# A change to a kernel

A Trainium2 kernel in Tile. Each change is traced through the code before it is run; then its result is given, and at the end why.

## The reference

~~~python
import jax, jax.numpy as jnp
from jax import lax
import numpy as np
D_MODEL = 2048
BATCH = 1
SEQ = 512
DEPTH = 1
HEAD_DIM = 128
N_HEADS_A = D_MODEL // 256
N_KV_A = max(1, N_HEADS_A // 4)
N_HEADS_B = D_MODEL // 256
GRID_W = 64
NA_ROWS = 8
NA_COLS = 16
Q_BLOCK = 128
ROPE_THETA = 10000.0
ROPE_AXIS_DIM = HEAD_DIM // 2
D_FF = -(-(8 * D_MODEL) // (3 * 256)) * 256
NORM_EPS = 1e-6
IN_SPLITS = (
    N_HEADS_A * HEAD_DIM,
    N_KV_A * HEAD_DIM,
    N_KV_A * HEAD_DIM,
    N_HEADS_B * HEAD_DIM,
    N_HEADS_B * HEAD_DIM,
    N_HEADS_B * HEAD_DIM,
    D_MODEL,
    D_MODEL,
)
D_IN = sum(IN_SPLITS)
kernel_name = "hybrid_gqa_natten_gated_encoder_block"
def rms_norm(x, w):
    xf = x.astype(jnp.float32)
    y = xf * lax.rsqrt(jnp.mean(xf * xf, axis=-1, keepdims=True) + NORM_EPS)
    return (y * w.astype(jnp.float32)).astype(x.dtype)
def axial_rope_tables(S):
    t = jnp.arange(S, dtype=jnp.int32)
    row = (t // GRID_W).astype(jnp.float32)
    col = (t % GRID_W).astype(jnp.float32)
    inv = ROPE_THETA ** (-jnp.arange(0, ROPE_AXIS_DIM, 2, dtype=jnp.float32) / ROPE_AXIS_DIM)
    ang = jnp.concatenate([row[:, None] * inv[None], col[:, None] * inv[None]], axis=-1)
    return jnp.cos(ang), jnp.sin(ang)
def apply_rope(x, cos, sin):
    xf = x.astype(jnp.float32).reshape(*x.shape[:-1], HEAD_DIM // 2, 2)
    x0, x1 = xf[..., 0], xf[..., 1]
    c = cos[None, :, None, :]
    s = sin[None, :, None, :]
    out = jnp.stack([x0 * c - x1 * s, x0 * s + x1 * c], axis=-1)
    return out.reshape(x.shape).astype(x.dtype)
def global_gqa(q, k, v):
    B, S, HQ, hd = q.shape
    KVH = k.shape[2]
    G = HQ // KVH
    nb = S // Q_BLOCK
    scale = hd ** -0.5
    qb = q.reshape(B, nb, Q_BLOCK, KVH, G, hd).transpose(1, 0, 2, 3, 4, 5)
    def one_block(qblk):
        s = jnp.einsum('bqkgd,bskd->bkgqs', qblk, k).astype(jnp.float32) * scale
        p = jax.nn.softmax(s, axis=-1).astype(v.dtype)
        return jnp.einsum('bkgqs,bskd->bqkgd', p, v)
    o = lax.map(one_block, qb)
    return o.transpose(1, 0, 2, 3, 4, 5).reshape(B, S, HQ * hd)
def neighbourhood_attention(q, k, v, rpb):
    B, S, H, hd = q.shape
    rows = S // GRID_W
    kr = min(NA_ROWS, rows)
    nk = kr * NA_COLS
    nb = S // Q_BLOCK
    scale = hd ** -0.5
    t = jnp.arange(S, dtype=jnp.int32)
    r = t // GRID_W
    col = t % GRID_W
    rs = jnp.clip(r - kr // 2, 0, rows - kr)
    cs = jnp.clip(col - NA_COLS // 2, 0, GRID_W - NA_COLS)
    key_r = rs[:, None, None] + jnp.arange(kr, dtype=jnp.int32)[None, :, None]
    key_c = cs[:, None, None] + jnp.arange(NA_COLS, dtype=jnp.int32)[None, None, :]
    shape3 = (S, kr, NA_COLS)
    idx = (key_r * GRID_W + key_c).reshape(nb, Q_BLOCK, nk)
    rel_r = jnp.broadcast_to(key_r - r[:, None, None] + (NA_ROWS - 1), shape3).reshape(nb, Q_BLOCK, nk)
    rel_c = jnp.broadcast_to(key_c - col[:, None, None] + (NA_COLS - 1), shape3).reshape(nb, Q_BLOCK, nk)
    qb = q.reshape(B, nb, Q_BLOCK, H, hd).transpose(1, 0, 2, 3, 4)
    def one_block(args):
        qblk, ib, rr, rc = args
        kb = k[:, ib]
        vb = v[:, ib]
        bias = rpb[:, rr, rc].astype(jnp.float32)
        s = jnp.einsum('bqhd,bqnhd->bhqn', qblk, kb).astype(jnp.float32) * scale + bias[None]
        p = jax.nn.softmax(s, axis=-1).astype(v.dtype)
        return jnp.einsum('bhqn,bqnhd->bqhd', p, vb)
    o = lax.map(one_block, (qb, idx, rel_r, rel_c))
    return o.transpose(1, 0, 2, 3, 4).reshape(B, S, H * hd)
def setup_inputs(seed: int = 0) -> dict:
    key = jax.random.key(seed)
    ks = jax.random.split(key, 20)
    f32 = jnp.float32
    D = D_MODEL
    def w(k, shape, fan_in):
        return jax.random.normal(k, shape, f32) * (fan_in ** -0.5)
    def gain(k, shape):
        return 1.0 + 0.05 * jax.random.normal(k, shape, f32)
    return {
        "x": jax.random.normal(ks[0], (BATCH, SEQ, D), f32),
        "c": jax.random.normal(ks[1], (BATCH, D), f32),
        "w_ada": w(ks[2], (DEPTH, D, 6 * D), D) * 0.5,
        "b_ada": 0.02 * jax.random.normal(ks[3], (DEPTH, 6 * D), f32),
        "norm1_w": gain(ks[4], (DEPTH, D)),
        "w_in": w(ks[5], (DEPTH, D, D_IN), D),
        "q_norm_w": gain(ks[6], (DEPTH, HEAD_DIM)),
        "k_norm_w": gain(ks[7], (DEPTH, HEAD_DIM)),
        "nat_rpb": 0.1 * jax.random.normal(ks[8], (DEPTH, N_HEADS_B, 2 * NA_ROWS - 1, 2 * NA_COLS - 1), f32),
        "w_oa": w(ks[9], (DEPTH, N_HEADS_A * HEAD_DIM, D), N_HEADS_A * HEAD_DIM),
        "w_ob": w(ks[10], (DEPTH, N_HEADS_B * HEAD_DIM, D), N_HEADS_B * HEAD_DIM),
        "w_out": w(ks[11], (DEPTH, D, D), D),
        "norm2_w": gain(ks[12], (DEPTH, D)),
        "w_ffn_gate": w(ks[13], (DEPTH, D, D_FF), D),
        "w_ffn_up": w(ks[14], (DEPTH, D, D_FF), D),
        "w_ffn_down": w(ks[15], (DEPTH, D_FF, D), D_FF),
        "final_w": gain(ks[16], (D,)),
    }
def reference(x, c, w_ada, b_ada, norm1_w, w_in, q_norm_w, k_norm_w, nat_rpb,
              w_oa, w_ob, w_out, norm2_w, w_ffn_gate, w_ffn_up, w_ffn_down, final_w):
    B, S, D = x.shape
    cos, sin = axial_rope_tables(S)
    offs = np.cumsum(IN_SPLITS)[:-1].tolist()
    c_act = jax.nn.silu(c)
    for l in range(DEPTH):
        mod = c_act @ w_ada[l] + b_ada[l]
        sh1, sc1, g1, sh2, sc2, g2 = [m[:, None, :] for m in jnp.split(mod, 6, axis=-1)]
        h = rms_norm(x, norm1_w[l]) * (1.0 + sc1) + sh1
        proj = h @ w_in[l]
        qa, ka, va, qb, kb, vb, ga, gb = jnp.split(proj, offs, axis=-1)
        qa = qa.reshape(B, S, N_HEADS_A, HEAD_DIM)
        ka = ka.reshape(B, S, N_KV_A, HEAD_DIM)
        va = va.reshape(B, S, N_KV_A, HEAD_DIM)
        qa = apply_rope(rms_norm(qa, q_norm_w[l]), cos, sin)
        ka = apply_rope(rms_norm(ka, k_norm_w[l]), cos, sin)
        ya = global_gqa(qa, ka, va)
        yb = neighbourhood_attention(
            qb.reshape(B, S, N_HEADS_B, HEAD_DIM),
            kb.reshape(B, S, N_HEADS_B, HEAD_DIM),
            vb.reshape(B, S, N_HEADS_B, HEAD_DIM),
            nat_rpb[l])
        merged = jax.nn.sigmoid(ga) * (ya @ w_oa[l]) + jax.nn.sigmoid(gb) * (yb @ w_ob[l])
        x = x + g1 * (merged @ w_out[l])
        h2 = rms_norm(x, norm2_w[l]) * (1.0 + sc2) + sh2
        ff = (jax.nn.silu(h2 @ w_ffn_gate[l]) * (h2 @ w_ffn_up[l])) @ w_ffn_down[l]
        x = x + g2 * ff
    return rms_norm(x, final_w)
_drawn_inputs = setup_inputs
def setup_inputs(seed=0):
    import zlib
    import numpy as np
    out = dict(_drawn_inputs(seed))
    spreads = {}
    factors = {'b_ada': 3.074,
     'norm1_w': 8.0,
     'q_norm_w': 8.0,
     'k_norm_w': 8.0,
     'nat_rpb': 8.0,
     'norm2_w': 3.782}
    for name, (base, spread) in spreads.items():
        noise = np.random.default_rng([zlib.crc32(name.encode()), seed]).standard_normal(out[name].shape)
        drawn = base * np.exp(spread * noise) if base else spread * noise
        out[name] = __import__('jax').numpy.asarray(drawn.astype(out[name].dtype))
    for name, factor in factors.items():
        out[name] = (out[name] * factor).astype(out[name].dtype)
    return out
~~~

## The kernel

This version passes the check below. Parts that the changes do not touch are left out, as marked.

~~~python
import itertools
from contextlib import ExitStack
import numpy as np
import concourse.bass as bass
import concourse.tile as tile
from concourse import mybir
from concourse._compat import with_exitstack
from concourse.masks import make_identity
F32 = mybir.dt.float32
F32R = mybir.dt.float32r
AF = mybir.ActivationFunctionType
ALU = mybir.AluOpType
AX = mybir.AxisListType
P = 128
D = 2048
T = 512
NT = T // P
KT = D // P
HD = 128
GRID_W = 64
ROWS = T // GRID_W
WIN = 16
HALF = WIN // 2
DFF = 5632
FT = DFF // P
EPS = 1e-6
SCALE = HD ** -0.5
NEG = -1.0e30
QA, KA, VA, QB, KB, VB, GA, GB = 0, 1024, 1280, 1536, 2560, 3584, 4608, 6656
RPB_R, RPB_C = 2 * ROWS - 1, 2 * WIN - 1
TB_PAD = 240
TB_LEN = 945
TB_RUN = 720
def token_order(a):
    n, d = a.shape
    return np.ascontiguousarray(a.reshape(ROWS, GRID_W, d).transpose(1, 0, 2)).reshape(n, d)
def grid_order(a):
    n, d = a.shape
    return np.ascontiguousarray(a.reshape(GRID_W, ROWS, d).transpose(1, 0, 2)).reshape(n, d)
SLICES = [(0, 1), (1, 2)] + [(k, k + 2) for k in range(2, KT, 2)]
# ... lines 41 to 52 left out
def window_masks():
    def block(i, b0, b1):
        m = np.full((P, (b1 - b0) * P), NEG, np.float32)
        for p in range(P):
            col = i * WIN + p // ROWS
            cs = min(max(col - HALF, 0), GRID_W - WIN)
            for kc in range((i + b0) * WIN, (i + b1) * WIN):
                if cs <= kc < cs + WIN:
                    o = (kc - (i + b0) * WIN) * ROWS
                    m[p, o:o + ROWS] = 0.0
        return m
    return np.concatenate([block(1, -1, 2), block(0, 0, 2), block(NT - 1, -1, 1)], axis=1)
@with_exitstack
def encoder_block(ctx: ExitStack, tc, xp, c, w_ada, b_ada, norm1_w, w_in, q_norm_w, k_norm_w, tb,
                  w_oa, w_ob, w_out, norm2_w, w_gate, w_up, w_down, final_w, rope, wmask, out):
    nc = tc.nc
    V, S, G = nc.vector, nc.scalar, nc.gpsimd
    const = ctx.enter_context(tc.tile_pool(name="const", bufs=1))
    small = ctx.enter_context(tc.tile_pool(name="small", bufs=4))
    ps = ctx.enter_context(tc.tile_pool(name="ps", bufs=1, space=bass.MemoryType.PSUM))
    edge = ctx.enter_context(tc.tile_pool(name="edge", bufs=1, side="right"))
    edge.tile([P, 56], F32, name="edge")
    wp = tc.alloc_tile_pool(name="wp", bufs=3, side="right")
    io = tc.alloc_tile_pool(name="io", bufs=3, side="right")
    wbufs = {"raw": 4, "w": 3, "pad": 0, "at": 0}
    def wtile(tag, at=None):
        at = wbufs["at"] if at is None else at
        return wp.tile([P, 1024 + wbufs["pad"]], F32R, tag=tag, name=tag, bufs=wbufs["w"])[:, at:at + 1024]
    dram = ctx.enter_context(tc.tile_pool(name="dram", bufs=1, space=bass.MemoryType.DRAM))
    def bank(tag):
        return ps.tile([P, 512], F32, tag=tag, name=tag, bufs={"mm": 4, "S": 2, "T": 1, "Y": 1}[tag])
    const.tile([P, 32], F32, name="left_edge")
    ident = const.tile([P, P], F32, name="ident")
    make_identity(nc, ident)
    ones = const.tile([P, P], F32, name="ones")
    V.memset(ones, 1.0)
    ones_r = const.tile([P, P], F32R, name="ones_r")
    V.tensor_copy(ones_r, ones)
    def split(hi, lo, src, eng=V):
        S.activation(hi, src, AF.Copy)
        eng.tensor_sub(lo, src, hi)
    def pair(pool, tag, width, bufs):
        return (pool.tile([P, width], F32R, tag=tag + "h", name=tag + "h", bufs=bufs),
                pool.tile([P, width], F32R, tag=tag + "l", name=tag + "l", bufs=bufs))
    def mm3(o, lh, ll, rh, rl, start, stop, **kw):
        nc.tensor.matmul(o, lh, rh, start=start, stop=False, **kw)
        nc.tensor.matmul(o, lh, rl, start=False, stop=False, **kw)
        nc.tensor.matmul(o, ll, rh, start=False, stop=stop, **kw)
    def unit(w, k0, nk, c0, ncol):
        raw = wp.tile([P, 1024], F32, tag="raw", name="raw", bufs=wbufs["raw"])
        r3 = raw[:, :nk * ncol].rearrange("p (k n) -> p k n", k=nk)
        nc.sync.dma_start(r3, w[k0 * P:(k0 + nk) * P, c0:c0 + ncol].rearrange("(k p) n -> p k n", p=P))
        return raw[:, :nk * ncol], r3
    def wsplit(w, k0, nk, c0, ncol, eng=V):
        raw, _ = unit(w, k0, nk, c0, ncol)
        hi, lo = wtile("whi"), wtile("wlo")
        split(hi[:, :nk * ncol], lo[:, :nk * ncol], raw, eng)
        v = lambda t: t[:, :nk * ncol].rearrange("p (k n) -> p k n", k=nk)
        return v(hi), v(lo)
    bg = []
    later = []
    def pump():
        while later:
            later.pop(0)()
        if bg:
            try:
                next(bg[0])
            except StopIteration:
                bg.pop(0)
                pump()
    def form1(ws, c0, g, xs, banks, evac, eng=V):
        nk = 8 // g
        n = len(xs)
        for k0 in range(0, n, nk):
            m = min(nk, n - k0)
            for w, bs in zip(ws, banks):
                hi, lo = wsplit(w, k0, m, c0, g * P, eng)
                for kk in range(m):
                    xh, xl = xs[k0 + kk]
                    for j in range(g):
                        sl = slice(j * P, (j + 1) * P)
                        mm3(bs[j], hi[:, kk, sl], lo[:, kk, sl], xh, xl, k0 + kk == 0, k0 + kk == n - 1)
                pump()
        for wi, bs in enumerate(banks):
            for j in range(g):
                evac(wi, j, bs[j])
    def form2(w, c0, xs, evac, r0=0, eng=V, tiles=range(NT)):
        n = len(xs)
        banks = {i: bank("mm") for i in tiles}
        for k0 in range(0, n, 2):
            m = min(2, n - k0)
            hi, lo = wsplit(w, r0 + k0, m, c0, 512, eng)
            for kk in range(m):
                xh, xl = xs[k0 + kk]
                for i in tiles:
                    sl = slice(i * P, (i + 1) * P)
                    mm3(banks[i], xh[:, sl], xl[:, sl], hi[:, kk], lo[:, kk], k0 + kk == 0, k0 + kk == n - 1)
            pump()
        for i in tiles:
            evac(i, banks[i])
    def rsqrt_mean(ssq, n, width):
        ms = small.tile([P, 24], F32, tag="ms", name="ms")[:, :width]
        r = small.tile([P, 24], F32, tag="rr", name="rr")[:, :width]
        t = small.tile([P, 24], F32, tag="rt", name="rt")[:, :width]
        V.tensor_scalar(ms, ssq, 1.0 / n, EPS, op0=ALU.mult, op1=ALU.add)
        S.activation(t, ms, AF.Sqrt)
        V.reciprocal(r, t)
        V.tensor_mul(t, r, r)
        V.tensor_mul(t, t, ms)
        V.tensor_scalar(t, t, -0.5, 1.5, op0=ALU.mult, op1=ALU.add)
        V.tensor_mul(r, r, t)
        return r
    def square(src, acc):
        junk = io.tile([P, 512], F32, tag="io", name="junk")
        S.activation(junk, src, AF.Square, accum_out=acc)
    def row_rstd(acc):
        ssq = small.tile([P, 1], F32, tag="ssq", name="ssq")
        V.reduce_sum(ssq, acc, axis=AX.X)
        return rsqrt_mean(ssq, D, 1)
    vrow = io.tile([P, 512], F32, tag="io", name="vrow")[:112, :P]
# ... lines 173 to 180 left out
    vec = const.tile([P, 112], F32, name="vec")
    V.tensor_copy(vec, vps[:, :112])
    cact = const.tile([P, KT], F32, name="cact")
# ... lines 184 to 186 left out
    s1 = const.tile([P, KT], F32, name="s1")
    t1 = const.tile([P, KT], F32, name="t1")
    s2 = const.tile([P, KT], F32, name="s2")
    t2 = const.tile([P, KT], F32, name="t2")
    accp = io
    def ada_units(cols, w, pool=None):
        nj = len(cols)
        nk = 1024 // (nj * w)
        for k0 in range(0, KT, nk):
            raw = (pool or wp).tile([P, 1024], F32, tag="raw", name="raw", bufs=5 if pool else wbufs["raw"])
            r4 = raw.rearrange("p (k c n) -> p k c n", k=nk, c=nj)
            for j, col in enumerate(cols):
                src = w_ada[k0 * P:(k0 + nk) * P, col:col + w]
                nc.sync.dma_start(r4[:, :, j], src.rearrange("(k p) n -> p k n", p=P))
            yield [(k0 + e, raw[:, e * nj * w:(e + 1) * nj * w]) for e in range(nk)]
    def ada_acc(cols, w, bias, pool=None):
        acc = accp.tile([P, 512], F32, tag="acc", name="acc", bufs=2)[:, :len(cols) * w]
        if bias:
            G.memset(acc, 0.0)
            nc.sync.dma_start(acc[0:1, :], b_ada[:, cols[0]:cols[0] + w])
        for parts in ada_units(cols, w, pool):
            for k, part in parts:
                if k == 0 and not bias:
                    V.tensor_scalar(acc, part, cact[:, k:k + 1], None, op0=ALU.mult)
                else:
                    V.scalar_tensor_tensor(acc, part, cact[:, k:k + 1], acc, op0=ALU.mult, op1=ALU.add)
            yield None
        yield acc
    def ada_done(y, k0, n, s, b_s, nw, t, b_t):
        sl = slice(k0, k0 + n)
        V.tensor_add(s[:, sl], y[:, :n], b_s[:, sl])
        V.tensor_add(t[:, sl], y[:, n:2 * n], b_t[:, sl])
        V.scalar_tensor_tensor(s[:, sl], s[:, sl], 1.0, nw[:, sl], op0=ALU.add, op1=ALU.mult)
    def ada_mod(sh, sc, k0, n, to, pool=None):
        for acc in ada_acc((sc + k0 * P, sh + k0 * P), n * P, False, pool):
            if acc is None:
                yield
        with tc.high_priority():
            y = bank("Y")
            for j in range(2 * n):
                nc.tensor.matmul(y[:, j:j + 1], acc[:, j * P:(j + 1) * P], ones[:, 0:1], start=True, stop=True)
            ada_done(y, k0, n, *to)
        yield
    def ada_gate(col, q, dst):
        for acc in ada_acc((col + q * 512,), 512, True):
            if acc is None:
                yield
        hi, lo = (io.tile([P, 512], F32R, tag="io", name="ada_s") for _ in range(2))
        split(hi, lo, acc)
        y = bank("Y")
        nc.tensor.matmul(y, ones_r, hi, start=True, stop=False)
        nc.tensor.matmul(y, ones_r, lo, start=False, stop=True)
        o = io.tile([P, 512], F32, tag="io", name="ada_o")
        V.tensor_copy(o[0:1, :], y[0:1, :])
        nc.sync.dma_start(dst[q], o[0:1, :])
        yield
    def rows(dst, src):
        for q in range(4):
            nc.sync.dma_start(dst[:, q * 512:(q + 1) * 512], src[q].partition_broadcast(P).rearrange("p o d -> p (o d)"))
    p_h = tc.alloc_tile_pool(name="p_h", bufs=1, side="left")
    xt = [[p_h.tile([P, 512], F32, tag=f"h{4 * q + i}h", name=f"xt{i}{q}") for q in range(4)]
          for i in range(NT)]
    p_q = tc.alloc_tile_pool(name="p_q", bufs=1, side="left")
    st = lambda dt: p_q.tile([P, 512], dt, tag="st", name="st", bufs=2 * NT)
    q_acc = [st(F32) for _ in range(NT)]
    rp = p_q.tile([P, NT, 2, HD], F32, name="rp")
    p_x = tc.alloc_tile_pool(name="p_x", bufs=1, side="right")
    g_acc = [p_x.tile([P, T], F32, name=f"g_acc{j}") for j in range(12)]
    ssq = p_x.tile([P, 64], F32, name="ssqx")[:, :NT]
    for i in range(NT):
        acc = small.tile([P, 4], F32, tag="acc4", name="acc4")
        bn = small.tile([P, 2, 6], F32, tag="bn", name="bn")
        mv = small.tile([P, 2], F32, tag="mv", name="mv")
# ... lines 260 to 270 left out
    xnT = [p_h.tile([P, T], F32, tag=f"h{k}l", name=f"xnT{k}") for k in range(KT)]
# ... lines 272 to 283 left out
    sg_a = [dram.tile([P, T], F32, name=f"sga{j}") for j in range(KT)]
    sg_b = [dram.tile([P, T], F32, name=f"sgb{j}") for j in range(KT)]
# ... lines 286 to 288 left out
    hT = []
# ... lines 290 to 302 left out
    def features(k0, k1):
        with tc.high_priority():
            for k in range(k0, k1):
                hf = io.tile([P, T], F32, tag="io", name="hf")
                S.activation(hf, xnT[k], AF.Identity, scale=s1[:, k:k + 1], bias=t1[:, k:k + 1])
                hT.append(pair(p_h, f"h{k}", T, 1))
                split(*hT[k], hf)
    A_ENDS, B_ENDS = (0, 1, 2, 4, 8, 12, 16), (0, 2, 6, 10, 14, 16)
    GROUPS = ((QA, q_acc, A_ENDS), (GA, g_acc[:4], A_ENDS), (GA + 512, g_acc[4:8], B_ENDS), (GA + 1024, g_acc[8:], B_ENDS))
# ... lines 312 to 318 left out
        hi, lo = wsplit(w_in, k0, len(ks), KA, 512)
# ... lines 320 to 360 left out
    for j in range(12):
        nc.sync.dma_start(sg_a[j], g_acc[j])
    p_x.release()
    def keep_gate(dst):
        def evac(w, j, b):
            o = io.tile([P, T], F32, tag="go", name="go", bufs=2)
            V.tensor_copy(o, b)
            nc.sync.dma_start(dst[j], o)
        return evac
    def gates(dst, base, j0, j1, eng=V):
        for j in range(j0, j1, 2):
            form1([w_in], base + j * P, 2, hT, [[bank("mm"), bank("mm")]], keep_gate(dst[j:]), eng)
    p_a = tc.alloc_tile_pool(name="p_a", bufs=1, side="right")
    nc.sync.dma_start(rp, rope.rearrange("p (i s d) -> p i s d", i=NT, s=2))
    nw = {}
    for nm, w in (("q", q_norm_w), ("k", k_norm_w)):
        nw[nm] = small.tile([P, HD], F32, tag=f"nw{nm}", name=f"nw{nm}", bufs=1)
        nc.sync.dma_start(nw[nm], w.partition_broadcast(P).rearrange("p o d -> p (o d)"))
    def head_ssq(src, nh, acc):
        for h in range(nh):
            junk = io.tile([P, 512], F32, tag="io", name="junk")[:, :HD]
            S.activation(junk, src[:, h * HD:(h + 1) * HD], AF.Square, accum_out=acc[:, h:h + 1])
    def norm_rope(src, nh, i, r, w, dst):
        n = nh * HD
        h3 = lambda a: a[:, :n].rearrange("p (h d) -> p h d", h=nh)
        bt = lambda a: a.unsqueeze(1).to_broadcast([P, nh, a.shape[1]])
        a, b, rot = (p_a.tile([P, 512], F32, tag="rt", name="rt", bufs=3) for _ in range(3))
        for h in range(nh):
            hs = slice(h * HD, (h + 1) * HD)
            V.scalar_tensor_tensor(b[:, hs], src[:, hs], r[:, h:h + 1], w, op0=ALU.mult, op1=ALU.mult)
        G.tensor_mul(h3(a), h3(b), bt(rp[:, i, 0, :]))
        for e in range(2):
            V.tensor_mul(h3(rot)[:, :, e::2], h3(b)[:, :, 1 - e::2], bt(rp[:, i, 1, e::2]))
        V.tensor_add(a[:, :n], a[:, :n], rot[:, :n])
        tp = bank("T")
        for h in range(nh):
            nc.tensor.transpose(tp[:, h * P:(h + 1) * P], a[:, h * HD:(h + 1) * HD], ident)
        hi, lo = (d.rearrange("p (h t) -> p h t", h=nh)[:, :, i * P:(i + 1) * P] for d in dst)
        split(hi, lo, h3(tp))
    kT = pair(p_a, "k", 2 * T, 1)
    def rstds(srcs, nh):
        ssq = small.tile([P, 16], F32, tag="ssq16", name="ssq16")[:, :NT * nh]
        for i, src in enumerate(srcs):
            head_ssq(src, nh, ssq[:, nh * i:nh * i + nh])
        r = rsqrt_mean(ssq, HD, NT * nh)
        return [r[:, nh * i:nh * i + nh] for i in range(NT)]
    vA = []
    for i, r in enumerate(rstds(kv, 2)):
        norm_rope(kv[i], 2, i, r, nw["k"], kT)
    q = pair(p_a, "q", 4 * T, 1)
    for i, r in enumerate(rstds(q_acc, 4)):
        norm_rope(q_acc[i], 4, i, r, nw["q"], q)
    for i in range(NT):
        v = st(F32R)
        vA.append((v[:, :256], v[:, 256:]))
        split(*vA[i], kv[i][:, 256:])
    y_d = [dram.tile([P, T], F32, name=f"y{h}") for h in range(16)]
    def keep_y(h, yb):
        o = io.tile([P, T], F32, tag="y", name="yo", bufs=2)
        S.activation(o, yb, AF.Copy)
        nc.sync.dma_start(y_d[h], o)
    def softmax(pool, src, scale, w, bufs=2):
        mx = small.tile([P, 1], F32, tag="mx", name="mx")
        V.reduce_max(mx, src, axis=AX.X)
        V.tensor_scalar(mx, mx, -scale, None, op0=ALU.mult)
        e = pool.tile([P, 512], F32, tag="e", name="e", bufs=bufs)[:, :w]
        sm = small.tile([P, 1], F32, tag="sm", name="sm")
        S.activation(e, src, AF.Exp, bias=mx, scale=scale, accum_out=sm)
        rs = small.tile([P, 1], F32, tag="rs", name="rs")
        V.reciprocal(rs, sm)
        V.tensor_scalar(e, e, rs, None, op0=ALU.mult)
        return e
    def att_a(h, q, j, kv):
        kh, kl = (t[:, kv * T:(kv + 1) * T] for t in kT)
        vs = slice(kv * HD, (kv + 1) * HD)
        pts = []
        for i in range(NT):
            if i % 2 == 0:
                pts.append(pair(p_a, "pt", 2 * T, 3))
            sl = slice(j * T + i * P, j * T + (i + 1) * P)
            sc = bank("S")
            mm3(sc, q[0][:, sl], q[1][:, sl], kh, kl, True, True)
            e = softmax(p_a, sc, SCALE, T)
            tp = bank("T")
            for k in range(NT):
                nc.tensor.transpose(tp[:, k * P:(k + 1) * P], e[:, k * P:(k + 1) * P], ident)
            hi, lo = (t.rearrange("p (k q) -> p k q", k=NT)[:, :, i % 2 * P:(i % 2 + 1) * P] for t in pts[-1])
            split(hi, lo, tp.rearrange("p (k q) -> p k q", k=NT))
        yb = bank("Y")
        for n, pt in enumerate(pts):
            ys = yb[:, n * 256:(n + 1) * 256]
            for k in range(NT):
                ks = slice(k * 256, (k + 1) * 256)
                mm3(ys, vA[k][0][:, vs], vA[k][1][:, vs], pt[0][:, ks], pt[1][:, ks], k == 0, k == NT - 1)
        keep_y(h, yb)
    for h in range(4):
        att_a(h, q, h, 0)
    q1 = [st(F32) for _ in range(NT)]
    form2(w_in, QA + 512, hT, lambda i, b: S.activation(q1[i], b, AF.Copy), eng=G)
    gates(sg_a, GA, 12, 16, G)
    q = pair(p_a, "q", 4 * T, 1)
    for i, r in enumerate(rstds(q1, 4)):
        norm_rope(q1[i], 4, i, r, nw["q"], q)
    for h in range(4):
        att_a(4 + h, q, h, 1)
    p_a.release()
    p_q.release()
    bg.extend(ada_mod(3 * D, 4 * D, k, 2, (s2, b_sc2, n2, t2, b_sh2)) for k in range(0, KT, 2))
    gates(sg_b, GB, 0, 8, G)
    p_b = tc.alloc_tile_pool(name="p_b", bufs=1, side="right")
    msk = p_b.tile([P, 7 * P], F32, name="msk")
    nc.sync.dma_start(msk, wmask)
    KR = [(0, 2), (0, 3), (1, 4), (2, 4)]
    MS = [3 * P, 0, 0, 5 * P]
    def bias_of(h):
        raw = p_b.tile([P, 768], F32, tag="braw", name="braw", bufs=1)[:, :TB_RUN]
# ... lines 477 to 479 left out
        bm = p_b.tile([P, 7 * P], F32, tag="bm", name="bm", bufs=2)
# ... lines 481 to 487 left out
    def att_b(h, q, k, v, vs):
        bm = bias_of(h)
        pt = [t.rearrange("p (k q) -> p k q", k=NT) for t in pair(p_b, "pt", NT * T, 1)]
        for i in range(NT):
            sl = slice(i * P, (i + 1) * P)
            k0, k1 = KR[i]
            w = (k1 - k0) * P
            sc = bank("S")
            ks = slice(k0 * P, k1 * P)
            mm3(sc[:, :w], q[0][:, sl], q[1][:, sl], k[0][:, ks], k[1][:, ks], True, True)
            s = p_b.tile([P, 384], F32, tag="sb", name="sb", bufs=2)[:, :w]
            V.scalar_tensor_tensor(s, sc[:, :w], SCALE, bm[:, MS[i]:MS[i] + w], op0=ALU.mult, op1=ALU.add)
            e = softmax(p_b, s, 1.0, w, 3)
            tp = bank("T")
            for j in range(k1 - k0):
                nc.tensor.transpose(tp[:, j * P:(j + 1) * P], e[:, j * P:(j + 1) * P], ident)
            split(pt[0][:, k0:k1, sl], pt[1][:, k0:k1, sl], tp[:, :w].rearrange("p (k q) -> p k q", q=P))
        yb = bank("Y")
        qr = {0: (0, 2), 1: (0, 3), 2: (1, 4), 3: (2, 4)}
        for n, kk in enumerate((1, 2, 0, 3)):
            a, b = qr[kk]
            qs = slice(a * P, b * P)
            mm3(yb[:, qs], v[kk][0][:, vs], v[kk][1][:, vs], pt[0][:, kk, qs], pt[1][:, kk, qs],
                n == 0, n == NT - 1, skip_group_check=True)
        keep_y(8 + h, yb)
    g1_d = [dram.tile([1, 512], F32, name=f"g1d{q}") for q in range(4)]
    g2_d = [dram.tile([1, 512], F32, name=f"g2d{q}") for q in range(4)]
    for half in range(2):
        v = [pair(p_b, "v", 512, NT) for _ in range(NT)]
        form2(w_in, VB + half * 512, hT, lambda i, b: split(*v[i], b))
        for hp in range(2):
            h0 = half * 4 + hp * 2
            qk = [pair(p_b, "qk", T, 6) for _ in range(4)]
            form1([w_in], QB + h0 * HD, 2, hT, [[bank("mm"), bank("mm")]], lambda w, j, b: split(*qk[j], b))
            form1([w_in], KB + h0 * HD, 2, hT, [[bank("mm"), bank("mm")]], lambda w, j, b: split(*qk[2 + j], b))
            for j in range(2):
                att_b(h0 + j, qk[j], qk[2 + j], v, slice((hp * 2 + j) * HD, (hp * 2 + j + 1) * HD))
    bg.extend(ada_gate(2 * D, q, g1_d) for q in range(4))
    bg.extend(ada_gate(5 * D, q, g2_d) for q in range(4))
    gates(sg_b, GB, 8, KT)
    p_b.release()
    p_h.release()
    gpool = tc.alloc_tile_pool(name="gpool", bufs=1, side="left")
    gate = gpool.tile([P, D], F32, name="gate1")
    accp = gpool
    p_m = tc.alloc_tile_pool(name="p_m", bufs=1, side="left")
    mT = [pair(p_m, f"m{k}", T, 1) for k in range(KT)]
    p_y = tc.alloc_tile_pool(name="p_y", bufs=1, side="right")
    yT = [pair(p_y, f"y{k}", T, 1) for k in range(KT)]
    for h in range(KT):
        yr = wp.tile([P, 1024], F32, tag="raw", name="yr", bufs=4)[:, :T]
        nc.sync.dma_start(yr, y_d[h])
        split(*yT[h], yr)
    def gated(src, dst):
        def evac(w, j, b):
            g = io.tile([P, T], F32, tag="io", name="g")
            nc.sync.dma_start(g, src[j])
            S.activation(g, g, AF.Sigmoid)
            o = p_y.tile([P, T], F32, tag="o", name="o", bufs=4)
            V.tensor_mul(o, g, b)
            dst.append(o)
        return evac
    for j in range(0, KT, 2):
        ma, mb = [], []
        form1([w_oa], j * P, 2, yT[:8], [[bank("mm"), bank("mm")]], gated(sg_a[j:], ma))
        form1([w_ob], j * P, 2, yT[8:], [[bank("mm"), bank("mm")]], gated(sg_b[j:], mb))
        for e in range(2):
            V.tensor_add(ma[e], ma[e], mb[e])
            split(*mT[j + e], ma[e])
    p_y.release()
    io.release()
    wp.release()
    wp = tc.alloc_tile_pool(name="wf", bufs=1, side="right", reuse_waits="tile")
    io = tc.alloc_tile_pool(name="io2", bufs=3, side="right", reuse_waits="tile")
    wbufs.update(raw=5, w=5, pad=64)
    x2_d = dram.tile([P, NT, D], F32, name="x2d")
    p_r = tc.alloc_tile_pool(name="p_r", bufs=1, side="right", reuse_waits="tile")
    x2 = [p_r.tile([P, D], F32, tag=f"x{i}", name=f"x{i}") for i in range(NT)]
    sq2 = [small.tile([P, 4], F32, tag=f"sq{i}", name=f"sq{i}", bufs=1) for i in range(NT)]
    n3 = [p_r.tile([P, 512], F32, tag=f"n{i}", name=f"n{i}") for i in range(NT)]
    def load_x():
        rows(gate, g1_d)
        for i in range(NT):
            nc.sync.dma_start(x2[i], xp[i * P:(i + 1) * P, :])
    later.append(load_x)
    def residual(cc, g, ssq, eng, keep=None):
        cs = slice(cc * 512, (cc + 1) * 512)
        def evac(i, b):
            o = io.tile([P, 512], F32, tag="io", name="ro")
            V.tensor_mul(o, b, g[:, cs])
            eng.tensor_add(x2[i][:, cs], x2[i][:, cs], o)
            if ssq:
                square(x2[i][:, cs], ssq[i][:, cc:cc + 1])
            if keep is not None:
                nc.sync.dma_start(keep[:, i, cs], x2[i][:, cs])
        return evac
    for cc in range(3):
        form2(w_out, cc * 512, mT, residual(cc, gate, sq2, G, x2_d))
    for pr in ((0, 1), (2, 3)):
        form2(w_out, 3 * 512, mT, lambda i, b: residual(3, gate, sq2, V if i % 2 else G, x2_d)(i, b), tiles=pr)
        for i in pr:
            r = row_rstd(sq2[i])
            lo3, hi1 = x2[i][:, :1536], x2[i][:, 1536:]
            if i % 2:
                S.activation(n3[i], hi1, AF.Copy, scale=r)
                S.activation(lo3, lo3, AF.Copy, scale=r)
            else:
                V.tensor_scalar(lo3, lo3, r, None, op0=ALU.mult)
                V.tensor_scalar(n3[i], hi1, r, None, op0=ALU.mult)
    while bg:
        pump()
    p_m.release()
    gpool.release()
    ORDER = (1, 2, 3, 5, 6, 7, 4)
    HALVES = ((1,), (2, 3), (5, 6), (7, 4)), ((1,), (2, 4), (5, 6), (7, 3))
    BANK = {1: "mm", 2: "mm", 3: "mm", 5: "mm", 6: "S", 7: "S", 4: "Y"}
    def form_pool(name, side):
        return tc.alloc_tile_pool(name=name, bufs=1, side=side, reuse_waits="tile")
    def half(t, n=2):
        return t.rearrange("p (a q n) -> p a q n", q=2, n=256) if n == 2 else t.rearrange("p (q n) -> p q n", q=2)
    def split7(parts, tiles, kinds):
        d = {}
        for (src, views), (hi, lo), rs in zip(parts, tiles, kinds):
            split(hi, lo, src)
            for r, v in zip(rs, views):
                d[r] = (v(hi), v(lo))
        return d
    def wforms(w, k0, c0):
        rt = []
        for a in range(2):
            raw, r3 = unit(w, k0 + 2 * a, 2, c0, 512)
            rt.append((raw, r3[:, :, :256], r3[:, :, 256:]))
        (_, b11, b12), (r1, b21, b22) = rt
        ta = wp.tile([P, 1024], F32, tag="ta", name="ta", bufs=2)
        tb = wp.tile([P, 1024], F32, tag="tb", name="tb", bufs=1)
        t1, t2_ = (half(ta)[:, a] for a in range(2))
        t3, t4 = (half(tb)[:, a] for a in range(2))
        V.tensor_sub(t1, b12, b11)
        V.tensor_sub(t2_, b22, t1)
        V.tensor_sub(t3, b22, b12)
        V.tensor_sub(t4, t2_, b21)
        hl = [[wtile(t) for t in ("whi", "wlo")] for _ in range(4)]
        col = lambda e: lambda t: t.rearrange("p (q n) -> p q n", q=2)[:, :, e * 256:(e + 1) * 256]
        blk = lambda e: lambda t: half(t)[:, e]
        g0 = [t[:, :512].rearrange("p (q n) -> p q n", q=2) for t in hl[0]]
        return split7(((b11, (lambda t: t,)), (r1, (col(0), col(1))), (ta, (blk(0), blk(1))), (tb, (blk(0), blk(1)))),
                      [g0] + hl[1:], HALVES[0])
    def xforms(pool, e, o, full=False):
        sa = wp.tile([P, 1024], F32, tag="ta", name="sa", bufs=2)
        sb = wp.tile([P, 1024], F32, tag="tb", name="sb", bufs=1)
        a11, a21 = e[:, :512], e[:, 512:]
        a12, a22 = o[:, :512], o[:, 512:]
        V.tensor_add(sa[:, :512], a21, a22)
        V.tensor_sub(sa[:, 512:], sa[:, :512], a11)
        G.tensor_sub(sb[:, :512], a11, a21)
        G.tensor_sub(sb[:, 512:], a12, sa[:, 512:])
        tl = [[pool.tile([P, 512 if n == 0 else 1024], F32R, tag=f"x{n}{t}", name=f"x{n}{t}") for t in "hl"]
              for n in range(4)]
        blk = lambda n: lambda t: t[:, n * 512:(n + 1) * 512].rearrange("p (q n) -> p q n", q=2)
        d = {}
        if full:
            h21 = [wtile(t, 0)[:, :512] for t in ("whi", "wlo")]
            split(*tl[0], a11)
            split(*h21, a21)
            split(*tl[1], o)
            d["21"] = tuple(blk(0)(t) for t in h21)
            for n, rs in ((0, (1,)), (1, (2, 4))):
                for j, r in enumerate(rs):
                    d[r] = tuple(blk(j)(t) for t in tl[n])
            d.update(split7(((sa, (blk(0), blk(1))), (sb, (blk(0), blk(1)))), tl[2:], HALVES[1][2:]))
            return d
        return split7(((a11, (blk(0),)), (o, (blk(0), blk(1))), (sa, (blk(0), blk(1))), (sb, (blk(0), blk(1)))),
                      tl, HALVES[1])
    def group7(wsrc, xs, order, dst):
# ... lines 662 to 674 left out
        with tc.high_priority():
            p1 = io.tile([P, 512], F32, tag="io", name="p1").rearrange("p (c n) -> p c n", c=2)
# ... lines 677 to 683 left out
            V.tensor_sub(d21, d21, p[4])
    wbufs["at"] = 16
    SU = KT // 4
    FU = FT // 4
    f_x = [form_pool(f"f{n}", "left") for n in range(3)]
    def raw_tile(name):
        return wp.tile([P, 1024], F32, tag="raw", name=name, bufs=wbufs["raw"])
    turn = itertools.cycle("SST")
    def h2_unit(s):
        eo = [raw_tile("eo") for _ in range(2)]
        for a in range(2):
            for q in range(2):
                k = 4 * s + 2 * a + q
                tp = bank(next(turn) if s < 2 else "T")
                for i in range(NT):
                    src = n3[i][:, (k - 12) * P:(k - 11) * P] if k >= 12 else x2[i][:, k * P:(k + 1) * P]
                    nc.tensor.transpose(tp[:, i * P:(i + 1) * P], src, ident)
                S.activation(half(eo[a])[:, :, q], tp.rearrange("p (t n) -> p t n", t=2), AF.Identity,
                             scale=s2[:, k:k + 1], bias=t2[:, k:k + 1])
        return eo
    hx = {}
    ff_d = [dram.tile([P, 2048], F32, name=f"ffd{n}") for n in range(FU)]
# ... lines 706 to 727 left out
    def c_tile():
        c = c_p.tile([P, 2048], F32, tag="c", name="c", bufs=3)
        return c, c.rearrange("p (a t q n) -> p a t q n", a=2, t=2, q=2)
    for n in range(FU):
# ... lines 732 to 743 left out
        for a in range(2):
            sl = slice(a * 1024, (a + 1) * 1024)
            V.tensor_mul(cs[1][:, sl], cs[1][:, sl], cs[0][:, sl])
        (nc.sync if n < FU - 1 else nc.scalar).dma_start(ff_d[n], cs[1])
    c_p.release()
    f3.release()
    for p in f_x[::-1]:
        p.release()
    wbufs["at"] = 0
    def reload():
        nonlocal x2, g2
        x2 = [p_c.tile([P, D], F32, name=f"xr{i}") for i in range(NT)]
        g2 = p_c.tile([P, D], F32, name="g2")
        rows(g2, g2_d)
        for i in range(NT):
            nc.sync.dma_start(x2[i], x2_d[:, i])
    p_c = form_pool("p_c", "right")
    g2 = None
    later.append(reload)
    p_fl = form_pool("p_fl", "left")
    p_f = form_pool("p_f", "left")
    class Tokens:
        def __init__(self, t):
            self.t = t
        def __getitem__(self, ix):
            t, c = divmod(ix[1].start // P, 2)
            return self.t[:, t, c * P:(c + 1) * P]
    class FF:
        def __init__(self, pool, u0, n):
            self.pool, self.u0, self.n, self.pairs = pool, u0, n, {}
        def __len__(self):
            return 4 * self.n
        def __getitem__(self, k):
            j, q = divmod(k, 2)
            if j not in self.pairs:
# ... lines 779 to 781 left out
                hl = [self.pool.tile([P, 1024], F32R, tag=f"f{j}{t}", name=f"f{j}{t}") for t in "hl"]
# ... lines 783 to 793 left out
    sq3 = [small.tile([P, 4], F32, tag=f"sq{i}", name=f"sq3{i}", bufs=1) for i in range(NT)]
    p_l = form_pool("p_l", "left")
    fw = p_l.tile([P, D], F32, name="fw")
# ... lines 797 to 799 left out
        hi, lo = pair(p_l, f"w{cc}", 4 * 512, 1)
# ... lines 801 to 805 left out
    for i in range(NT):
# ... lines 807 to 815 left out
        for cc in range(4):
            cs = slice(cc * 512, (cc + 1) * 512)
            V.scalar_tensor_tensor(x2[i][:, cs], x2[i][:, cs], r, fw[:, cs], op0=ALU.mult, op1=ALU.mult)
            nc.sync.dma_start(out[i * P:(i + 1) * P, cs], x2[i][:, cs])
    p_l.release()
    p_fl.release()
    p_c.release()
    io.release()
    wp.release()
def kernel(x, c, w_ada, b_ada, norm1_w, w_in, q_norm_w, k_norm_w, nat_rpb, w_oa, w_ob, w_out, norm2_w,
           w_ffn_gate, w_ffn_up, w_ffn_down, final_w):
    import concourse.bacc as bacc
    from concourse.bass_utils import run_bass_kernel_spmd
    f = np.ascontiguousarray
    nh = nat_rpb.shape[1]
    flat = np.asarray(nat_rpb)[0].transpose(0, 2, 1).reshape(nh, -1)
    tb = np.zeros((nh, ROWS, TB_LEN), nat_rpb.dtype)
    for r in range(ROWS):
        tb[:, r, TB_PAD - 7 + r:TB_PAD - 7 + r + RPB_R * RPB_C] = flat
    tb = tb.reshape(nh * ROWS, TB_LEN)
    arrays = {
        "xp": token_order(np.asarray(x)[0]), "c": f(c), "w_ada": f(w_ada[0]), "b_ada": f(b_ada),
        "norm1_w": f(norm1_w), "w_in": f(w_in[0]), "q_norm_w": f(q_norm_w), "k_norm_w": f(k_norm_w), "tb": tb,
        "w_oa": f(w_oa[0]), "w_ob": f(w_ob[0]), "w_out": f(w_out[0]), "norm2_w": f(norm2_w),
        "w_gate": f(w_ffn_gate[0]), "w_up": f(w_ffn_up[0]), "w_down": f(w_ffn_down[0]), "final_w": f(final_w),
        "rope": rope_tables(), "wmask": window_masks(),
    }
    nc = bacc.Bacc("TRN2", target_bir_lowering=False, num_devices=1, dynamic_dma_scratch_size=1024)
    aps = {n: nc.dram_tensor(f"in_{n}", a.shape, mybir.dt.from_np(a.dtype), kind="ExternalInput").ap()
           for n, a in arrays.items()}
    out = nc.dram_tensor("out_0", (T, D), F32, kind="ExternalOutput").ap()
    with tile.TileContext(nc) as tc:
        encoder_block(tc, **aps, out=out)
    r = run_bass_kernel_spmd(nc, [{f"in_{n}": a for n, a in arrays.items()}], core_ids=[0])
    return grid_order(np.asarray(r.results[0]["out_0"]))[None]
~~~

## The check

Each version is built for the chip and then run in the instruction-level simulator with its race detector on. The run must end, and the outputs must be finite and agree with the reference within bounds. A version can fail by a data race, a semaphore race, a deadlock, NaN or inf, wrong values, a read of memory that it has not written, or a refusal by the build. The simulator fills memory that was never written with NaN and refuses most reads of bytes that still belong to an earlier tile. Tile gives a tile its slot at its first write; tiles of one tag take their slots in the order in which the code first writes them, while other ready work may be reordered; a deadlock over slots is found when the kernel is built.

## Change 1, to the kernel above

~~~diff
--- before.py
+++ after.py
@@ -1,5 +1,7 @@
+import collections
+import functools
 import itertools
-from contextlib import ExitStack
+from contextlib import ExitStack, nullcontext
 import numpy as np
 import concourse.bass as bass
 import concourse.tile as tile
@@ -74,10 +76,20 @@
     edge.tile([P, 56], F32, name="edge")
     wp = tc.alloc_tile_pool(name="wp", bufs=3, side="right")
     io = tc.alloc_tile_pool(name="io", bufs=3, side="right")
-    wbufs = {"raw": 4, "w": 3, "pad": 0, "at": 0}
+    aside = tc.alloc_tile_pool(name="aside", bufs=2, side="right")
+    wbufs = {"raw": 4, "w": 3, "at": 0}
+    wq = None
+    taken = collections.Counter()
+    def buffer(tag, shape, dt, first, name=None):
+        more = {"raw": 1, "whi": 2, "wlo": 2}[tag] if wq else 0
+        taken[tag] += 1
+        n = taken[tag] % (first + more)
+        return (wp if n < first else wq).tile(shape, dt, tag=tag, name=name or tag, bufs=first if n < first else more)
+    def raw_tile(name="raw"):
+        return buffer("raw", [P, 1024], F32, wbufs["raw"], name)
     def wtile(tag, at=None):
         at = wbufs["at"] if at is None else at
-        return wp.tile([P, 1024 + wbufs["pad"]], F32R, tag=tag, name=tag, bufs=wbufs["w"])[:, at:at + 1024]
+        return buffer(tag, [P, 1024 + 64], F32R, wbufs["w"])[:, at:at + 1024]
     dram = ctx.enter_context(tc.tile_pool(name="dram", bufs=1, space=bass.MemoryType.DRAM))
     def bank(tag):
         return ps.tile([P, 512], F32, tag=tag, name=tag, bufs={"mm": 4, "S": 2, "T": 1, "Y": 1}[tag])
@@ -99,7 +111,7 @@
         nc.tensor.matmul(o, lh, rl, start=False, stop=False, **kw)
         nc.tensor.matmul(o, ll, rh, start=False, stop=stop, **kw)
     def unit(w, k0, nk, c0, ncol):
-        raw = wp.tile([P, 1024], F32, tag="raw", name="raw", bufs=wbufs["raw"])
+        raw = raw_tile()
         r3 = raw[:, :nk * ncol].rearrange("p (k n) -> p k n", k=nk)
         nc.sync.dma_start(r3, w[k0 * P:(k0 + nk) * P, c0:c0 + ncol].rearrange("(k p) n -> p k n", p=P))
         return raw[:, :nk * ncol], r3
@@ -112,7 +124,7 @@
     bg = []
     later = []
     def pump():
-        while later:
+        if later:
             later.pop(0)()
         if bg:
             try:
@@ -188,12 +200,12 @@
     t1 = const.tile([P, KT], F32, name="t1")
     s2 = const.tile([P, KT], F32, name="s2")
     t2 = const.tile([P, KT], F32, name="t2")
-    accp = io
+    accp = aside
     def ada_units(cols, w, pool=None):
         nj = len(cols)
         nk = 1024 // (nj * w)
         for k0 in range(0, KT, nk):
-            raw = (pool or wp).tile([P, 1024], F32, tag="raw", name="raw", bufs=5 if pool else wbufs["raw"])
+            raw = pool.tile([P, 1024], F32, tag="raw", name="raw", bufs=5) if pool else raw_tile()
             r4 = raw.rearrange("p (k c n) -> p k c n", k=nk, c=nj)
             for j, col in enumerate(cols):
                 src = w_ada[k0 * P:(k0 + nk) * P, col:col + w]
@@ -221,7 +233,9 @@
         for acc in ada_acc((sc + k0 * P, sh + k0 * P), n * P, False, pool):
             if acc is None:
                 yield
-        with tc.high_priority():
+        if pool is None:
+            yield
+        with tc.high_priority() if pool else nullcontext():
             y = bank("Y")
             for j in range(2 * n):
                 nc.tensor.matmul(y[:, j:j + 1], acc[:, j * P:(j + 1) * P], ones[:, 0:1], start=True, stop=True)
@@ -233,6 +247,7 @@
                 yield
         hi, lo = (io.tile([P, 512], F32R, tag="io", name="ada_s") for _ in range(2))
         split(hi, lo, acc)
+        yield
         y = bank("Y")
         nc.tensor.matmul(y, ones_r, hi, start=True, stop=False)
         nc.tensor.matmul(y, ones_r, lo, start=False, stop=True)
@@ -363,7 +378,7 @@
     p_x.release()
     def keep_gate(dst):
         def evac(w, j, b):
-            o = io.tile([P, T], F32, tag="go", name="go", bufs=2)
+            o = aside.tile([P, T], F32, tag="go", name="go")
             V.tensor_copy(o, b)
             nc.sync.dma_start(dst[j], o)
         return evac
@@ -388,7 +403,7 @@
         for h in range(nh):
             hs = slice(h * HD, (h + 1) * HD)
             V.scalar_tensor_tensor(b[:, hs], src[:, hs], r[:, h:h + 1], w, op0=ALU.mult, op1=ALU.mult)
-        G.tensor_mul(h3(a), h3(b), bt(rp[:, i, 0, :]))
+        V.tensor_mul(h3(a), h3(b), bt(rp[:, i, 0, :]))
         for e in range(2):
             V.tensor_mul(h3(rot)[:, :, e::2], h3(b)[:, :, 1 - e::2], bt(rp[:, i, 1, e::2]))
         V.tensor_add(a[:, :n], a[:, :n], rot[:, :n])
@@ -404,19 +419,28 @@
             head_ssq(src, nh, ssq[:, nh * i:nh * i + nh])
         r = rsqrt_mean(ssq, HD, NT * nh)
         return [r[:, nh * i:nh * i + nh] for i in range(NT)]
+    def normed(srcs, nh, w, dst):
+        rs = rstds(srcs, nh)
+        for i, r in enumerate(rs):
+            norm_rope(srcs[i], nh, i, r, w, dst)
+            yield
+    def values():
+        for i in range(NT):
+            v = st(F32R)
+            vA.append((v[:, :256], v[:, 256:]))
+            split(*vA[i], kv[i][:, 256:])
+            if i % 2:
+                yield
     vA = []
-    for i, r in enumerate(rstds(kv, 2)):
-        norm_rope(kv[i], 2, i, r, nw["k"], kT)
     q = pair(p_a, "q", 4 * T, 1)
-    for i, r in enumerate(rstds(q_acc, 4)):
-        norm_rope(q_acc[i], 4, i, r, nw["q"], q)
-    for i in range(NT):
-        v = st(F32R)
-        vA.append((v[:, :256], v[:, 256:]))
-        split(*vA[i], kv[i][:, 256:])
+    bg.extend([normed(kv, 2, nw["k"], kT), normed(q_acc, 4, nw["q"], q), values()])
+    q1 = [st(F32) for _ in range(NT)]
+    form2(w_in, QA + 512, hT, lambda i, b: S.activation(q1[i], b, AF.Copy))
+    while bg:
+        pump()
     y_d = [dram.tile([P, T], F32, name=f"y{h}") for h in range(16)]
     def keep_y(h, yb):
-        o = io.tile([P, T], F32, tag="y", name="yo", bufs=2)
+        o = aside.tile([P, T], F32, tag="y", name="yo")
         S.activation(o, yb, AF.Copy)
         nc.sync.dma_start(y_d[h], o)
     def softmax(pool, src, scale, w, bufs=2):
@@ -455,18 +479,17 @@
         keep_y(h, yb)
     for h in range(4):
         att_a(h, q, h, 0)
-    q1 = [st(F32) for _ in range(NT)]
-    form2(w_in, QA + 512, hT, lambda i, b: S.activation(q1[i], b, AF.Copy), eng=G)
-    gates(sg_a, GA, 12, 16, G)
     q = pair(p_a, "q", 4 * T, 1)
-    for i, r in enumerate(rstds(q1, 4)):
-        norm_rope(q1[i], 4, i, r, nw["q"], q)
+    bg.append(normed(q1, 4, nw["q"], q))
+    gates(sg_a, GA, 12, 16)
+    while bg:
+        pump()
     for h in range(4):
         att_a(4 + h, q, h, 1)
     p_a.release()
     p_q.release()
     bg.extend(ada_mod(3 * D, 4 * D, k, 2, (s2, b_sc2, n2, t2, b_sh2)) for k in range(0, KT, 2))
-    gates(sg_b, GB, 0, 8, G)
+    gates(sg_b, GB, 0, 8)
     p_b = tc.alloc_tile_pool(name="p_b", bufs=1, side="right")
     msk = p_b.tile([P, 7 * P], F32, name="msk")
     nc.sync.dma_start(msk, wmask)
@@ -524,20 +547,24 @@
                 att_b(h0 + j, qk[j], qk[2 + j], v, slice((hp * 2 + j) * HD, (hp * 2 + j + 1) * HD))
     bg.extend(ada_gate(2 * D, q, g1_d) for q in range(4))
     bg.extend(ada_gate(5 * D, q, g2_d) for q in range(4))
+    p_b.release()
+    p_y = tc.alloc_tile_pool(name="p_y", bufs=1, side="right", reuse_waits="tile")
+    yT = [pair(p_y, f"y{k}", T, 1) for k in range(KT)]
+    def attended():
+        for h in range(KT):
+            yr = raw_tile("yr")[:, :T]
+            nc.sync.dma_start(yr, y_d[h])
+            split(*yT[h], yr)
+            if h % 2:
+                yield
+    bg.insert(0, attended())
     gates(sg_b, GB, 8, KT)
-    p_b.release()
     p_h.release()
     gpool = tc.alloc_tile_pool(name="gpool", bufs=1, side="left")
     gate = gpool.tile([P, D], F32, name="gate1")
     accp = gpool
     p_m = tc.alloc_tile_pool(name="p_m", bufs=1, side="left")
     mT = [pair(p_m, f"m{k}", T, 1) for k in range(KT)]
-    p_y = tc.alloc_tile_pool(name="p_y", bufs=1, side="right")
-    yT = [pair(p_y, f"y{k}", T, 1) for k in range(KT)]
-    for h in range(KT):
-        yr = wp.tile([P, 1024], F32, tag="raw", name="yr", bufs=4)[:, :T]
-        nc.sync.dma_start(yr, y_d[h])
-        split(*yT[h], yr)
     def gated(src, dst):
         def evac(w, j, b):
             g = io.tile([P, T], F32, tag="io", name="g")
@@ -555,21 +582,19 @@
             V.tensor_add(ma[e], ma[e], mb[e])
             split(*mT[j + e], ma[e])
     p_y.release()
-    io.release()
-    wp.release()
-    wp = tc.alloc_tile_pool(name="wf", bufs=1, side="right", reuse_waits="tile")
-    io = tc.alloc_tile_pool(name="io2", bufs=3, side="right", reuse_waits="tile")
-    wbufs.update(raw=5, w=5, pad=64)
+    aside.release()
+    wq = tc.alloc_tile_pool(name="wq", bufs=1, side="right", reuse_waits="tile")
     x2_d = dram.tile([P, NT, D], F32, name="x2d")
     p_r = tc.alloc_tile_pool(name="p_r", bufs=1, side="right", reuse_waits="tile")
     x2 = [p_r.tile([P, D], F32, tag=f"x{i}", name=f"x{i}") for i in range(NT)]
     sq2 = [small.tile([P, 4], F32, tag=f"sq{i}", name=f"sq{i}", bufs=1) for i in range(NT)]
     n3 = [p_r.tile([P, 512], F32, tag=f"n{i}", name=f"n{i}") for i in range(NT)]
-    def load_x():
-        rows(gate, g1_d)
-        for i in range(NT):
-            nc.sync.dma_start(x2[i], xp[i * P:(i + 1) * P, :])
-    later.append(load_x)
+    def load_x(i):
+        if i == 0:
+            rows(gate, g1_d)
+        nc.sync.dma_start(x2[i], xp[i * P:(i + 1) * P, :])
+    later.append(lambda: None)
+    later.extend(functools.partial(load_x, i) for i in range(NT))
     def residual(cc, g, ssq, eng, keep=None):
         cs = slice(cc * 512, (cc + 1) * 512)
         def evac(i, b):
@@ -618,8 +643,8 @@
             raw, r3 = unit(w, k0 + 2 * a, 2, c0, 512)
             rt.append((raw, r3[:, :, :256], r3[:, :, 256:]))
         (_, b11, b12), (r1, b21, b22) = rt
-        ta = wp.tile([P, 1024], F32, tag="ta", name="ta", bufs=2)
-        tb = wp.tile([P, 1024], F32, tag="tb", name="tb", bufs=1)
+        ta = wq.tile([P, 1024], F32, tag="ta", name="ta", bufs=2)
+        tb = wq.tile([P, 1024], F32, tag="tb", name="tb", bufs=1)
         t1, t2_ = (half(ta)[:, a] for a in range(2))
         t3, t4 = (half(tb)[:, a] for a in range(2))
         V.tensor_sub(t1, b12, b11)
@@ -633,8 +658,8 @@
         return split7(((b11, (lambda t: t,)), (r1, (col(0), col(1))), (ta, (blk(0), blk(1))), (tb, (blk(0), blk(1)))),
                       [g0] + hl[1:], HALVES[0])
     def xforms(pool, e, o, full=False):
-        sa = wp.tile([P, 1024], F32, tag="ta", name="sa", bufs=2)
-        sb = wp.tile([P, 1024], F32, tag="tb", name="sb", bufs=1)
+        sa = wq.tile([P, 1024], F32, tag="ta", name="sa", bufs=2)
+        sb = wq.tile([P, 1024], F32, tag="tb", name="sb", bufs=1)
         a11, a21 = e[:, :512], e[:, 512:]
         a12, a22 = o[:, :512], o[:, 512:]
         V.tensor_add(sa[:, :512], a21, a22)
@@ -686,8 +711,6 @@
     SU = KT // 4
     FU = FT // 4
     f_x = [form_pool(f"f{n}", "left") for n in range(3)]
-    def raw_tile(name):
-        return wp.tile([P, 1024], F32, tag="raw", name=name, bufs=wbufs["raw"])
     turn = itertools.cycle("SST")
     def h2_unit(s):
         eo = [raw_tile("eo") for _ in range(2)]
@@ -750,16 +773,15 @@
     for p in f_x[::-1]:
         p.release()
     wbufs["at"] = 0
-    def reload():
-        nonlocal x2, g2
-        x2 = [p_c.tile([P, D], F32, name=f"xr{i}") for i in range(NT)]
-        g2 = p_c.tile([P, D], F32, name="g2")
-        rows(g2, g2_d)
-        for i in range(NT):
-            nc.sync.dma_start(x2[i], x2_d[:, i])
+    def reload(i):
+        if i == 0:
+            x2[:] = [p_c.tile([P, D], F32, name=f"xr{i}") for i in range(NT)]
+            rows(g2, g2_d)
+        nc.sync.dma_start(x2[i], x2_d[:, i])
     p_c = form_pool("p_c", "right")
-    g2 = None
-    later.append(reload)
+    g2 = p_c.tile([P, D], F32, name="g2")
+    later.append(lambda: None)
+    later.extend(functools.partial(reload, i) for i in range(NT))
     p_fl = form_pool("p_fl", "left")
     p_f = form_pool("p_f", "left")
     class Tokens:
@@ -820,6 +842,7 @@
     p_l.release()
     p_fl.release()
     p_c.release()
+    wq.release()
     io.release()
     wp.release()
 def kernel(x, c, w_ada, b_ada, norm1_w, w_in, q_norm_w, k_norm_w, nat_rpb, w_oa, w_ob, w_out, norm2_w,
~~~

### Trace

1. Hunks in order.
 - Pools: new right-side pool `aside` (bufs 2). `buffer` deals tags raw/whi/wlo round robin over `wp` and later `wq`. `wtile` is 1088 wide from the start.
 - `unit` uses `raw_tile()`.
 - `pump`: `while later` becomes `if later`.
 - `accp = aside`; `ada_units` uses `raw_tile()`.
 - `ada_mod`: an extra `yield` when `pool is None`, and no high priority there.
 - `ada_gate`: an extra `yield` after `split(hi, lo, acc)`.
 - "go" and "y" tiles move to `aside`; one `G.tensor_mul` becomes `V.tensor_mul`.
 - `normed` and `values` run as generators; q1's projection moves earlier.
 - `gates` lose `G` as engine.
 - `p_b` is released earlier, and `p_y`, `yT` and a generator `attended` go in front of the last `gates`.
 - `wf`/`io2` are replaced by keeping `wp`/`io` and adding `wq`.
 - `load_x` and `reload` are cut into four pieces behind an empty entry; ta/tb move to `wq`; releases follow.

2. Rotation. With `wq` None, `n = taken[tag] % first` is always below `first`, so every tile goes to `wp` with 4 or 3 buffers. Afterwards raw is 4+1 and whi/wlo are 3+2. For `wforms`, four consecutive whi tiles are at positions such as 1,2,3,4: two in `wp`, two in `wq`. At most three fall in `wp` and two in `wq`, which fits. The tile `h21` of `xforms(full=True)` occupies one more; how long it lives rests on omitted lines, so nothing is concluded from it.

3. Space. Early, six wide tiles add 6×256 = 1536 bytes; acc/go/y only move from `io` to `aside`. At the merge stage the sum is `wp` 41.5, `io` 6, `aside` 12, `p_y` 64+8, `gpool` 8+4, `p_m` 64: 207.5 KiB plus constants. In the FFN stage raw, w, ta and tb come to 41.5+33 = 74.5 KiB, against 20+42.5+8+4 = 74.5 before. The early total grows little and the FFN total does not grow. No printed line shows an overflow.

4. Release order on the right, where the pools are opened as edge, wp, io, aside, then p_x, p_a, p_b, p_y. `p_y.release()` precedes `aside.release()`, then `wq` is stacked on io. The end releases p_c, wq, io, wp. The stack order holds.

5. New engine uses. `V.tensor_mul(h3(a), h3(b), ...)` has SBUF operands only and starts at partition 0 on all of them, so the quadrant rule does not bite. The casts that `gates` moved from G to V read SBUF. Legal.

6. `normed` and `values` before the heads. `form2` pumps 8 times over `QA + 512`; then `while bg: pump()` drains the list. kT, q and all four `vA` entries are therefore written before `att_a(0, ...)`. The st tag has 8 buffers: q_acc 4 and kv (allocation omitted) share it with q1 and vA. q1's first writes come at evacuation, after `normed(q_acc)` has been emitted: normed(kv) takes pumps 1–4, normed(q_acc) 5–8. The evacuations follow, and vA follows kv's last reads. No cycle appears from printed lines.

7. `attended`: 16 heads, a yield after each odd one, so 8 pumps. It sits at index 0 before `gates(sg_b, GB, 8, KT)`, which pumps 16 times. All `yT` are written before the w_oa `form1`. `y_d` was stored earlier by `keep_y`. Closed.

8. The two extra yields lengthen background work. Question: does `load_x(0)`, whose line is `rows(gate, g1_d)`, still come after all four g1_d writes? Only `nc.sync.dma_start(dst[q], o[0:1, :])` at the end of each `ada_gate` writes them.
 - `ada_mod`, n = 2: w = 256, nj = 2, nk = 1024//512 = 2, so 16/2 = 8 yields of None; then the new yield; then the final one. That is 10 pumps each, formerly 9. StopIteration costs no pump, because `pump` calls itself again. Eight generators: 80, formerly 72.
 - `ada_gate`: nk = 1024//512 = 2, 8 yields, the new yield, the final one: 10, formerly 9. Four for g1_d: 40, formerly 36.
 - `attended`: 8 more, served ahead.
 Steps needed before the last g1_d write is emitted: 80+8+40 = 128. Formerly 72+36 = 108.

9. Pumps available between `bg.extend(ada_mod...)` and w_out.
 - `gates(sg_b, GB, 0, 8)`: 4 calls, n = 16, nk = 4, 4 pumps each: 16.
 - Each half: form2 on VB 8, four form1 calls of 4: 24; two halves 48.
 - `gates(..., 8, KT)`: 16.
 - w_oa and w_ob: n = 8, 2 pumps each, 16 calls: 32.
 Total 112. The old code ran `load_x` at the next pump, with 112 steps done against 108 needed, which agrees with a passing version.

10. The new version: pump 113 pops the empty entry and runs one step, so 113 steps are done. Pump 114 pops `load_x(0)` ahead of its background step. Of the 113, ada_mod and `attended` take 88, leaving 25: gates q = 0 and q = 1 finish (20), and q = 2 is 5 steps in. g1_d[0] and g1_d[1] are written; g1_d[2] and g1_d[3] are not. Yet `rows` loops `for q in range(4)` and reads all four. Tile orders a read after writes already traced; these writes are traced later, so no dependency can put them first. A recursive pump can occur only at a generator's end: q = 1 ended at pump 108, and its StopIteration came at pump 109, before the `later` entries exist. That changes no count. Printed code has no other pump in this span; `bias_of` is partly omitted and is not guessed at.

11. Remaining places. Evacuation of w_out's first pass comes after 8 pumps, so x2's four loads (pumps 2–5) are emitted. The 8th ada_mod, which holds an `aside` acc, completes early in the w_oa stage, before `aside.release()`; later gates use `gpool`. `reload` mutates `x2[:]`, and `residual` reads the same list; g2_d is written by `while bg: pump()` beforehand. These close.

12. Weighing. The `rows(gate, g1_d)` read of two DRAM tiles that nothing has yet written follows from trace order, on every schedule. The dealt whi/wlo slots are only a possible concern. If the read went through, NaN in `gate` would follow, but the read itself comes first. The forecast is a refused or NaN-filled read of unwritten memory at that load.

Verdict before the run: it reads memory that it has not written, or goes out of bounds (chance of passing: 8 in 100).

### Result

The version produced NaN or inf.

~~~text
NonfiniteError: g1d2_4704 has 65536 nan elements, 100%
~~~

## Trying a fix

Step 10 found it: `g1d2_4704` is `g1_d[2]`, read by `load_x(0)` before its traced write; 65536 is its 512 columns broadcast to 128 partitions. The four `g1_d` gates need 128 steps, and 113 are done. Queueing them before the `ada_mod` generators supplies the writes in time.

~~~diff
--- before.py
+++ after.py
@@ -489,4 +489,6 @@
     p_a.release()
     p_q.release()
+    g1_d = [dram.tile([1, 512], F32, name=f"g1d{q}") for q in range(4)]
+    bg.extend(ada_gate(2 * D, q, g1_d) for q in range(4))
     bg.extend(ada_mod(3 * D, 4 * D, k, 2, (s2, b_sc2, n2, t2, b_sh2)) for k in range(0, KT, 2))
     gates(sg_b, GB, 0, 8)
@@ -534,5 +536,4 @@
                 n == 0, n == NT - 1, skip_group_check=True)
         keep_y(8 + h, yb)
-    g1_d = [dram.tile([1, 512], F32, name=f"g1d{q}") for q in range(4)]
     g2_d = [dram.tile([1, 512], F32, name=f"g2d{q}") for q in range(4)]
     for half in range(2):
@@ -546,5 +547,4 @@
             for j in range(2):
                 att_b(h0 + j, qk[j], qk[2 + j], v, slice((hp * 2 + j) * HD, (hp * 2 + j + 1) * HD))
-    bg.extend(ada_gate(2 * D, q, g1_d) for q in range(4))
     bg.extend(ada_gate(5 * D, q, g2_d) for q in range(4))
     p_b.release()
~~~

All four `g1_d` writes are traced by pump 40, before `load_x(0)` at pump 114. The `ada_mod` work ends at step 128; `s2` and `t2` are first needed after the drain of `bg`. The generator open when `accp` changes ends at pump 88, before `aside.release()`. No tile is added, so space should stay equal. The remaining risks are slots under the new order and a later fault, perhaps in `reload` or left-out lines, that the NaN hid. Chance of passing: 82 in 100.

The patched version passed the check.

The run confirms the order and that the check passes; the patched version was not run on a chip. The patch cures the fault, since all four `g1_d` rows are traced by pump 40, and it undoes no line of the change. It gives up the early place of the `ada_mod` work, which now reaches into the `w_out` passes. `reload` needs no mending: `while bg: pump()` drains the `g2_d` writes first.

## Why change 1 failed

A read traced before its write gets no dependency on it, so here, with no drain of `bg` before `load_x(0)`, a count of pumps has to put the `g1_d` writes first. Before the change the counts did so: 108 steps were needed, and 112 pumps preceded `w_out`. That margin of four could not take the added yields and `attended`. A chip would be harmed too: the load would take whatever DRAM held there. Not run.

The trace in hindsight. Steps 8 to 10 decided it, and their counts agree with the result. Step 12 left open "refused or NaN-filled"; the result settles it: NaN was reported in the read's source.

Step 5 calls the work that `gates` moved from G to V "casts"; it is the subtraction `eng.tensor_sub(lo, src, hi)`, whose operands are in SBUF all the same. Step 6 is false in "vA follows kv's last reads": `split(*vA[i], kv[i][:, 256:])` is itself the last read of `kv[i]`. Its sharing of the `st` tag between "q_acc 4 and kv" is a guess, since kv's allocation is left out; were it so, q1 would hold the four freed slots and `vA[0]` would wait for a slot while kv is still live. The patched version keeps that order and it builds. The runs showed no second fault.

To carry over. When a change adds yields to generators stepped by a pump, or puts new ones ahead of them, recount the steps needed before each read of their results against the pumps the code makes before that read.
